# A change to a kernel

A Trainium2 kernel in raw Bass. Each change is traced through the code before it is run; then its result is given, and at the end why.

## The inputs

From the reference program:

~~~python
D_MODEL = 1024
BATCH = 1
SEQ = 256
DEPTH = 2
HEAD_DIM = 64
RET_HEADS = 4
FOX_HEADS = 4
RWKV_HEADS = 4
RET_W = RET_HEADS * HEAD_DIM
FOX_W = FOX_HEADS * HEAD_DIM
RWKV_W = RWKV_HEADS * HEAD_DIM
RET_CHUNK = 128
FOX_BLOCK = 128
ROPE_BASE = 10000.0
DECAY_LORA = 64
AAA_LORA = 64
GATE_LORA = 128
N_BRANCH = 3
D_FF = -(-(8 * D_MODEL) // (3 * 256)) * 256
NORM_EPS = 1e-6
RET_GN_EPS = 1e-5
RWKV_GN_EPS = 64e-5
RET_COLS = 4 * RET_W
FOX_COLS = 3 * FOX_W + FOX_HEADS
RWKV_COLS = 3 * RWKV_W + DECAY_LORA + AAA_LORA + GATE_LORA
GATE_COLS = N_BRANCH * D_MODEL
IN_COLS = RET_COLS + FOX_COLS + RWKV_COLS + GATE_COLS
GRID_W = 64
NQ_A = 4
NKV_A = 2
NQ_B = 4
NKV_B = 2
NH_C = 4
NQ_D = 4
NKV_D = 2
DIFF_DIM = HEAD_DIM // 2
BRANCH_W = 4 * HEAD_DIM
D_MIX = 4 * BRANCH_W
D_IN = (2 * NQ_A + 2 * NKV_A) * HEAD_DIM + (2 * NQ_B + 2 * NKV_B) * HEAD_DIM + 4 * NH_C * HEAD_DIM + (2 * NQ_D + 2 * NKV_D) * 2 * DIFF_DIM
Q_BLOCK = 128
WINDOW = 128
NA_KH = 8
NA_KW = 16
EPS = 1e-6
def setup_inputs(seed=0):
    out = dict(first_inputs(seed))
    for name, value in second_inputs(seed + 1).items():
        if name != "x":
            out[name + "_2"] = value
    return out
def setup_inputs(seed=0):
    import zlib
    import numpy as np
    out = dict(_drawn_inputs(seed))
    spreads = {}
    factors = {'ret_gn': 5.982,
     'fox_q_norm': 8.0,
     'fox_k_norm': 8.0,
     'rwkv_k_k': 8.0,
     'rwkv_k_a': 5.208,
     'rwkv_gn': 5.814,
     'norm_g_2': 6.055,
     'qn_a_2': 8.0,
     'kn_a_2': 8.0,
     'sink_b_2': 8.0,
     'rpb_c_2': 8.0,
     'lam_k1_2': 2.983,
     'lam_q2_2': 6.989,
     'lam_k2_2': 8.0,
     'subln_d_2': 8.0,
     'final_g_2': 2.783}
    for name, (base, spread) in spreads.items():
        noise = np.random.default_rng([zlib.crc32(name.encode()), seed]).standard_normal(out[name].shape)
        drawn = base * np.exp(spread * noise) if base else spread * noise
        out[name] = __import__('jax').numpy.asarray(drawn.astype(out[name].dtype))
    for name, factor in factors.items():
        out[name] = (out[name] * factor).astype(out[name].dtype)
    return out
~~~

## The kernel

This version passes the check below. Parts that the changes do not touch are left out, as marked.

~~~python
from contextlib import ExitStack
import numpy as np
import concourse.bass as bass
from concourse import mybir
F32 = mybir.dt.float32
F32R = mybir.dt.float32r
ALU = mybir.AluOpType
ACT = mybir.ActivationFunctionType
AX = mybir.AxisListType
P = 128
D = 1024
KT = D // P
S = 256
NT = S // P
DEPTH = 2
HD = 64
NH = 4
W4 = NH * HD
# ... lines 19 to 22 left out
CHUNK = 64
LEVELS = 6
RING = 6
# ... lines 26 to 49 left out
def constant_tables():
# ... lines 51 to 59 left out
    same = (j // CHUNK == i[None] // CHUNK)
    mid = j % CHUNK < CHUNK // 2
# ... lines 62 to 74 stand in the diff
        inv = (np.float32(10000.0) ** (-np.arange(n_half, dtype=np.float32) / np.float32(n_half))).astype(np.float32)
        ang = positions[:, None].astype(np.float32) * inv[None]
        c, s = np.cos(ang), np.sin(ang)
        return np.concatenate([c, c], 1), np.concatenate([-s, s], 1)
    def both(c, s, name):
# ... lines 80 to 100 left out
BRANCHES = [1, 0, 2]
# ... lines 102 to 114 left out
def put(ap, at, n):
    dims = [list(d) for d in ap.ap]
    dims.insert(at, [0, n])
    return bass.AP(tensor=ap.tensor, offset=ap.offset, ap=dims)
class Signal:
    def __init__(self, ctx, nc, name, per, step=1, credit=0):
        self.sem = ctx.enter_context(nc.semaphore(name)) if isinstance(name, str) else name
        self.per, self.step, self.credit = per, step, credit
    def after(self, layer, k):
        return self.sem, layer * (self.per * self.step) + (k + self.credit) * self.step
# ... lines 125 to 127 left out
def build(nc, x_in, w_in, w_fox, lora_w, p_all, w_out, w_gate_up, w_down, cols, vec1, mu, w_in2, w_out2,
          vec2, rpb, tables, out):
    with ExitStack() as ctx:
        def sb(name, shape):
            return ctx.enter_context(nc.sbuf_tensor(name, shape, F32))
        def sig(name, per, step=1, credit=0):
            return Signal(ctx, nc, name, per, step, credit)
        bank = [ctx.enter_context(nc.psum_tensor(f"bank{b}", [P, 512], F32)) for b in range(8)]
# ... lines 136 to 141 left out
        ring = sb("ring", [P, RING, 2048])
# ... lines 143 to 149 left out
        scratch = sb("scratch", [P, 14336])
        small = sb("small", [P, 512])
        tab, at = {}, 0
# ... lines 153 to 155 left out
        ident = tab["ident"]
# ... lines 157 to 162 left out
        gate = arena[:, 0:6144].rearrange("p (m s) -> p m s", m=24)
        rw = arena[:, 6144:8192].rearrange("p (t c) -> p t c", t=NT)
        z2 = arena[:, 0:NT * D_IN2].rearrange("p (t c) -> p t c", t=NT)
        def carve(base, *widths):
            got = []
            for w in widths:
                got.append(scratch[:, base:base + w])
                base += w
            return got
# ... lines 172 to 174 left out
        root = sb("root", [P, S])
# ... lines 176 to 182 left out
        in_high = [nc.alloc_sbuf_tensor_at(f"in_high{i}", [P, KT, 256], F32R, offset=ring_at + 8192 * (4 + i)) for i in range(2)]
        in_third = nc.alloc_sbuf_tensor_at("in_third", [P, KT, 256], F32R, offset=scratch_at + 4 * 2560)
        high2 = [(*in_high, in_third), (in_high[0], in_third, in_high[1])]
        in_low = [nc.alloc_sbuf_tensor_at(f"in_low{i}", [P, KT, 256], F32R, offset=ring_at + 8192 * i) for i in range(4)]
# ... lines 187 to 207 left out
        ring_in = [sig(f"ring_in{s}", U1[s], 16) for s in range(RING)]
# ... lines 209 to 217 left out
        in_hi = sig("in_high_done", 23)
        in_hi2 = goes_on(in_hi, G2)
        in_lo = sig("in_low_done", 23)
# ... lines 221 to 243 left out
        y_T = sig("y_T", 3)
# ... lines 245 to 279 left out
        rw_fc = sig("rw_fcopy", 1)
        rw_fd = sig("rw_fadd", 1)
        rw_fe = sig("rw_fexp", 1)
        rw_ep = sig("rw_ep", 1)
# ... lines 284 to 295 stand in the diff
        rt_qc = sig("rt_qc", 10)
        rt_ak = sig("rt_ak", 2)
# ... lines 298 to 313 stand in the diff
        mg = sig("merge_full", 12)
# ... lines 315 to 317 left out
        gt_n = sig("gates_scaled", 3)
# ... lines 319 to 350 left out
        passed = sig("passed", 0)
# ... lines 352 to 362 left out
        a_s = carve(10752, 1024)[0].rearrange("p (b c) -> p b c", b=2)
# ... lines 364 to 397 stand in the diff
        bias_raw = carve(4608, 2048)[0].rearrange("p (t h r c) -> p t h r c", t=NT, h=NH, r=4)
# ... lines 399 to 480 left out
        def _(pe):
# ... lines 482 to 512 left out
            def group(l, g):
                pe.wait_ge(*in_lo.after(l, g + 1))
                if g >= 4 and g % 2 == 0:
                    pe.wait_ge(*g_out.after(l, g - 2))
                for t in range(NT):
                    if g < PAIRED1:
                        last = half_pair(g, t, 2 * l)
                    else:
                        last = token_major(split_operands(g), bank[g % 4][:, t * 256:(t + 1) * 256], t)
                last.then_inc(g_full.sem, 1)
# ... lines 523 to 660 left out
            def rw_decay_sums(l):
                pe.wait_ge(*rw_lw.after(l, 1))
                for t in range(NT):
# ... lines 664 to 768 stand in the diff
                pe.wait_ge(*y_T.after(l, b + 1))
                s = SLOT1[23 + i]
                pe.wait_ge(*ring_in[s].after(l, SLOT1[:23 + i].count(s) + 1))
                w = ring[:, s, :].rearrange("p (k n) -> p k n", k=2)
# ... lines 773 to 1087 left out
        def _(act):
# ... lines 1089 to 1107 left out
            def in_split2(l, n):
                act.wait_ge(*ring_in2[n % 4].after(l, n // 4 + 1))
                f(high2[l][n % 3][:], ring[:, n % 4, :].rearrange("p (k n) -> p k n", k=KT), ACT.Copy).then_inc(in_hi2.sem, 1)
            def in_split(l, n, slots, done):
                act.wait_ge(*slots[n % 4].after(l, n // 4 + 1))
                f(in_high[n % 2][:], ring[:, n % 4, :].rearrange("p (k n) -> p k n", k=KT), ACT.Copy).then_inc(done.sem, 1)
# ... lines 1114 to 1120 stand in the diff
                if g == 0:
                    sums(2 * l)
                if g == 1:
                    act.wait_ge(*norms.root.after(2 * l, 1))
                b = bank[g % 4][:].rearrange("p (t c) -> p t c", t=2)
                if g < PAIRED1:
                    if g % 2:
                        to = rw[:, :, (g - 1) * 256:(g + 1) * 256] if g < 4 else rf[:, :, (g - 5) * 256:(g - 3) * 256]
                        for t in range(NT):
                            last = f(to[:, t], bank[(g - 1 + t) % 4][:], ACT.Copy, scale=rstd_x[:, t:t + 1])
                        last.then_inc(g_out.sem, 2)
                elif g < 11:
                    scaled(rf[:, :, (g - 4) * 256:(g - 3) * 256], b, rstd_x).then_inc(g_out.sem, 1)
# ... lines 1134 to 1140 stand in the diff
            def gate_tanh(l, i):
                act.wait_ge(*gt_n.after(l, i + 1))
                g_ = gate[:, 16 - 8 * i:24 - 8 * i, :]
                f(g_, g_, ACT.Tanh, scale=0.5).then_inc(gt.sem, 1)
            def y_copy(l, b, tp_s, to, from_bank, done, scale=1.0):
                act.wait_ge(*tp_s.after(l, b + 1))
                f(to, from_bank[:].rearrange("p (c s) -> p c s", c=2), ACT.Copy, scale=scale).then_inc(done.sem, 1)
# ... lines 1148 to 1171 left out
            for l in range(DEPTH):
# ... lines 1173 to 1191 left out
                f(w_g, bank[4][:], ACT.Copy).then_inc(rl_g.sem, 1)
# ... lines 1193 to 1195 left out
                f(w_ep, bank[5][:], ACT.Exp)
# ... lines 1197 to 1205 stand in the diff
                        act.wait_ge(*ret_tp.after(l, 2 * a + t + 1))
                        f(r_qkT[0:HD, a, :, t * P:(t + 1) * P], bank[4 + 2 * a + t][0:HD, :].rearrange("p (h s) -> p h s", h=NH),
                          ACT.Copy, scale=0.125 if a else 1.0).then_inc(ret_qk.sem, 1)
                act.wait_ge(*fox_x.after(l, 1))
                f(f_sp, f_sp, ACT.Exp)
                act.wait_ge(*rw_pre.after(l, 1))
                f(r_eg.rearrange("p (t c) -> p t c", t=NT), rf[:, :, 3 * W4:4 * W4], ACT.Tanh, scale=0.5).then_inc(ret_eg.sem, 1)
# ... lines 1213 to 1231 left out
                group(l, 13)
                copy(3)
# ... lines 1234 to 1264 stand in the diff
                y_copy(l, 2, y_tp, yT[:, 2], bank[4], y_T, 0.5)
                def high(part, it, half, use, used=None, pair=None):
                    act.wait_ge(*ring_in[3 * half + part].after(l, use + (FFN_BASE[3 * half + part] + 1)))
                    if used is not None:
                        act.wait_ge(*used)
                    f(w_split[part if pair is None else pair][:, 0, :], ring[:, 3 * half + part, :], ACT.Copy).then_inc(w_hi[part].sem, 1)
# ... lines 1271 to 1412 left out
        def _(dve):
            tt, ts, cp, red = nc.vector.tensor_tensor, nc.vector.tensor_scalar, nc.vector.tensor_copy, nc.vector.tensor_reduce
            stt, rec = nc.vector.scalar_tensor_tensor, nc.vector.reciprocal
# ... lines 1416 to 1445 left out
            def in_split2(l, n):
                dve.wait_ge(*in_hi2.after(l, n + 1))
                tt(in_low[n % 4][:], ring[:, n % 4, :].rearrange("p (k n) -> p k n", k=KT), high2[l][n % 3][:].bitcast(F32),
                   ALU.subtract).then_inc(in_lo2.sem, 1)
            def half_split2(l, n, half):
                dve.wait_ge(*in_hi2.after(l, n + 1))
                k = slice(4 * half, 4 * half + 4)
                last = tt(in_low[n % 4][:, k, :], ring[:, n % 4, :].rearrange("p (k n) -> p k n", k=KT)[:, k, :],
# ... lines 1454 to 1459 stand in the diff
                   ALU.subtract).then_inc(low.sem, 1)
            def rope(dst, t1, t2, src, heads, name, half):
                c, s = (tab[f"rope_{name}_{k}"].rearrange("p (t c) -> p t c", t=NT) for k in "cs")
# ... lines 1463 to 1477 left out
            def centre(dst, src, n, mean):
                red(mean, src, AX.X, ALU.add)
                fence()
                ts(mean, mean, 1.0 / HD, None, ALU.mult)
                fence()
                tt(dst, src, put(mean, 2, HD), ALU.subtract)
                fence()
            def attention(l, a, i0, n_items, comps, mask, sink=False, splits={}, between={}, causal=False, mixing={}):
                for n in range(n_items):
                    i = i0 + n
                    dve.wait_ge(*a.sc.after(l, i + 1))
                    src = bank[4 + n % 2][:]
                    w = seen(1, causal).stop
                    if mask is not None:
# ... lines 1492 to 1496 left out
                        src = a_s[:, n % 2, :]
# ... lines 1498 to 1502 left out
                    src = src.rearrange("p (t s) -> p t s", t=NT)
# ... lines 1504 to 1549 left out
            for l in range(DEPTH):
# ... lines 1551 to 1598 left out
                kk8 = w_kk.rearrange("p (g c) -> p g c", c=HD)
# ... lines 1600 to 1620 left out
                tt(heads(rows4(w_bon)), heads(v_), put(st[:, 64:72].rearrange("p (t h) -> p t h", t=NT), 3, HD), ALU.mult)
                dve.wait_ge(*rw_cum.after(l, 1))
# ... lines 1623 to 1638 stand in the diff
                fq = rf[:, :, FOX0:FOX0 + 2 * W4]
# ... lines 1640 to 1675 left out
                normalise(psum_[:, 0:8]).then_inc(y_ready.sem, 1)
# ... lines 1677 to 1687 stand in the diff
# ... lines 1688 to 1690 left out
                    src = bank[(23 + n) % 4][:].rearrange("p (f s) -> p f s", f=2)
                    g_, acc = (gate[:, 8 * c + 2 * f2:8 * c + 2 * f2 + 2, :] for c in (b, BRANCHES[0]))
                    if i == 0:
                        stt(g_, g_, 1.0, src, ALU.add, ALU.mult).then_inc(mg_out.sem, 1)
                        return
                    m = m_tmp[:, n % 2, :].rearrange("p (f s) -> p f s", f=2)
# ... lines 1697 to 1772 stand in the diff
                    dve.wait_ge(*rt_yrs.after(l, t + 1))
                    tt(y4, y4, put(s4, 2, HD), ALU.mult)
# ... lines 1775 to 1912 left out
                rope(q_rot, q_t1, q_t2, qk6(2560), 6, "half", 16).then_inc(b_rot.sem, 1)
# ... lines 1914 to 1951 left out
        def _(pool):
# ... lines 1953 to 1967 left out
            for l in range(DEPTH):
# ... lines 1969 to 1971 left out
# ... lines 1972 to 1990 stand in the diff
                norm(2 * l + 2)
            near = tab["near"].rearrange("p (t r c) -> p t r c", t=NT, r=4)
# ... lines 1993 to 2009 left out
        return np.concatenate([a[n].reshape(DEPTH, w) for n, w in zip(names, widths)], axis=1)
# ... lines 2011 to 2019 left out
        return np.concatenate([np.stack(halves, axis=1), by_columns(w, starts[paired:])], axis=1)
# ... lines 2021 to 2066 left out
~~~

## The check

Each version is built for the chip and then run in the instruction-level simulator with its race detector on. The run must end, and the outputs must be finite and agree with the reference within bounds. A version can fail by a data race, a semaphore race, a deadlock, NaN or inf, wrong values, a read of memory that it has not written, or a refusal by the build. The simulator fills memory that was never written with NaN and refuses most reads of bytes that still belong to an earlier tile.

## Change 1, to the kernel above

~~~diff
--- before.py
+++ after.py
@@ -62,13 +62,14 @@
     t["cum"] = same * ((j <= i[None]) * 1.0 - mid)
     t["sel"] = np.stack([(i // CHUNK == c) & ((i % CHUNK < CHUNK // 2) == m)
                          for c in range(2) for m in (True, False)], 1) * 1.0
-    strict, incl = same * (j < i[None]), same * (j <= i[None])
-    t["rmask"] = np.concatenate([strict, incl, strict, incl], 1)
+    m, c = j % CHUNK, np.arange(CHUNK)[None]
+    t["rmask"] = np.concatenate([m < c, m <= c], 1) * 1.0
+    t["id2"] = (m == c) * 1.0
     lev = []
     for l in range(LEVELS):
         s = 1 << l
-        lev.append((j // (2 * s) == i[None] // (2 * s)) & (j // s % 2 == 1) & (i[None] // s % 2 == 0))
-    t["lev0t"] = lev[0].T
+        lev.append((m // (2 * s) == c // (2 * s)) & (m // s % 2 == 1) & (c // s % 2 == 0))
+        lev.append((m // (2 * s) == c // (2 * s)) & (m // s % 2 == 0) & (c // s % 2 == 1))
     t["lev"] = np.concatenate(lev, 1)
     pos = np.arange(S, dtype=np.float32)
     def rope(n_half, positions):
@@ -284,12 +285,11 @@
         rw_cx = sig("rw_cx", 1)
         rw_ex = sig("rw_ex", 1)
         rw_pre = sig("rw_pre", 1)
-        rt_tp = sig("rt_tp", 8)
-        rt_T = sig("rt_T", 8)
-        rt_mat = sig("rt_mat", 8)
-        rt_msk = sig("rt_msk", 8)
-        rt_a = sig("rt_a", 2)
-        rt_t0 = sig("rt_t0", 2)
+        rt_tp = sig("rt_tp", 4)
+        rt_T = sig("rt_T", 4)
+        rt_mat = sig("rt_mat", 4)
+        rt_at = sig("rt_at", 2)
+        rt_msk = sig("rt_msk", 2)
         rt_p = sig("rt_p", 10)
         rt_pc = sig("rt_pc", 10)
         rt_q = sig("rt_q", 10)
@@ -298,16 +298,13 @@
         rt_akc = sig("rt_akc", 2)
         rt_tx = sig("rt_tx", 2)
         rt_txc = sig("rt_txc", 2)
-        rt_zz = sig("rt_zz", 2)
-        rt_vz = sig("rt_vz", 2)
         rt_rq = sig("rt_rq", 2)
         rt_rqc = sig("rt_rqc", 2)
-        rt_g = sig("rt_g", 2)
-        rt_gc = sig("rt_gc", 2)
         rt_h = sig("rt_h", 2)
         rt_hc = sig("rt_hc", 2)
         rt_s = sig("rt_s", 3)
         rt_sm = sig("rt_sm", 2)
+        rt_yc = sig("rt_yc", 2)
         rt_y = sig("rt_y", 2)
         rt_ysq = sig("rt_ysq", 2)
         rt_yrs = sig("rt_yrs", 2)
@@ -364,34 +361,41 @@
         a_p = carve(11776, 1024)[0].rearrange("p (b c) -> p b c", b=2)
         a_pt = carve(12800, 1024)[0].rearrange("p (b c) -> p b c", b=2)
         a_y = carve(13824, 512)[0]
-        mats = scratch[:, 0:2048].rearrange("p (h c) -> p h c", h=NH)
+        m_ka = carve(0, 512)[0].rearrange("p (o i c) -> p o i c", o=2, i=2)
+        m_at = carve(512, 512)[0].rearrange("p (o a i c) -> p o a i c", o=2, a=2, i=2)
         lo, w_ex, w_t1, w_t2 = carve(0, 512, 512, 512, 512)
-        m_t, m_tt, m_p = (a.rearrange("p (h c) -> p h c", h=NH) for a in carve(2048, 512, 512, 512))
+        m_tt, m_pr = (carve(b, 512)[0].rearrange("p (s a i c) -> p s a i c", s=2, a=2, i=2) for b in (2048, 3072))
         w_ep, w_em, w_lw = carve(2048, 512, 512, 512)
         m_tz = carve(3584, 512)[0].rearrange("p (h c) -> p h c", h=NH)
         w_a = carve(3584, 512)[0]
         w_lw_a = carve(3072, 1024)[0]
-        m_g = carve(4096, 512)[0].rearrange("p (h c) -> p h c", h=NH)
+        m_g, m_rq = (a.rearrange("p (c i d) -> p c i d", c=2, i=2) for a in carve(4096, 256, 256))
         w_b = carve(4096, 512)[0]
-        m_h = carve(4608, 512)[0].rearrange("p (h c v) -> p h c v", h=NH, c=2)
+        m_h = carve(4608, 256)[0].rearrange("p (c i v) -> p c i v", c=2, i=2)
         w_kk = carve(4608, 512)[0]
-        m_art = carve(5120, 1024)[0].rearrange("p (h c) -> p h c", h=NH)
+        m_art = carve(5120, 512)[0].rearrange("p (i a s) -> p i a s", i=2, a=2)
         w_lT = carve(5120, 768)[0].rearrange("p (a s) -> p a s", a=3)
-        m_bT, m_kT = (a.rearrange("p (h c) -> p h c", h=NH) for a in carve(6144, 512, 512))
+        m_bk = carve(6144, 512)[0].rearrange("p (a i s) -> p a i s", a=2, i=2)
         w_g = carve(7168, 512)[0]
         w_bon = carve(7680, 512)[0]
         w_rt = carve(8192, 512)[0]
         w_mu = carve(9728, 1024)[0]
-        w_x = carve(8704, 1024)[0].rearrange("p (t h c) -> p t h c", t=NT, h=NH)
-        w_bt, w_kt = carve(9728, 512, 512)
-        m_s = carve(10752, 768)[0].rearrange("p (n h v) -> p n h v", n=3, h=NH)
+        w_x = carve(8704, 1024)[0].rearrange("p (t a h c) -> p t a h c", t=NT, a=2, h=NH)
+        w_kt = carve(10240, 512)[0]
         w_y, w_c2 = carve(11520, 512, 256)
         w_f3 = st[:, 424:488]
-        w_fs = w_f3[:, 0:32].rearrange("p (n h c) -> p n h c", n=NT, h=NH)
-        w_fe = w_f3[:, 32:44].rearrange("p (n h) -> p n h", n=3)
-        kept = sb("kept", [P, 2560])
-        m_zz, m_bz, m_vz = (kept[:, i * 512:(i + 1) * 512].rearrange("p (h c v) -> p h c v", h=NH, c=2) for i in range(3))
-        m_rq = kept[0:HD, 1536:2560].rearrange("p (h c s) -> p h c s", h=NH, c=2)
+        w_fs = w_f3[:, 0:16].rearrange("p (n i c) -> p n i c", n=NT, i=2)
+        w_fe = w_f3[:, 32:38].rearrange("p (n i) -> p n i", n=3)
+        kept = sb("kept", [P, 1792])
+        m_s = kept[:, 0:768].rearrange("p (n i v) -> p n i v", n=3, i=2)
+        m_bb = kept[:, 768:1792].rearrange("p (t a i o c) -> p t a i o c", t=NT, a=2, i=2, o=2)
+        w_bt = m_bb[:, :, 1]
+        def rows_of(half):
+            return slice(half * HD, half * HD + HD)
+        corners = [(0, 0), (1, 0), (0, 1), (1, 1)]
+        def head_cols(t, i, o=0, n=HD):
+            c = t * W4 + (2 * i + o) * HD
+            return slice(c, c + n)
         q_rot = carve(0, 768)[0].rearrange("p (t h c) -> p t h c", t=NT, h=6)
         q_t1 = carve(768, 768)[0].rearrange("p (t h c) -> p t h c", t=NT, h=6)
         q_T, k_T = (a.rearrange("p (h s) -> p h s", h=2) for a in carve(1536, 512, 512))
@@ -664,105 +668,147 @@
                     last = mm(bank[5][:, t * W4:(t + 1) * W4], tab["cum"], w_lw[:, t * W4:(t + 1) * W4], start=True, stop=True)
                 last.then_inc(rw_cum.sem, 1)
                 for t in range(NT):
-                    for h in range(NH):
-                        c = (t * NH + h) * 4
-                        last = mm(bank[6][0:HD, c:c + 4], w_lw[:, t * W4 + h * HD:t * W4 + (h + 1) * HD], tab["sel"],
-                                  start=True, stop=True)
+                    for i in range(2):
+                        c = (t * 2 + i) * 4
+                        last = mm(bank[6][:, c:c + 4], w_lw[:, head_cols(t, i, n=P)], tab["sel"], start=True, stop=True)
                 last.then_inc(rw_fs.sem, 1)
             def rt_transposes(l, t):
                 if t == 0:
                     pe.wait_ge(*rw_pre.after(l, 1))
                     pe.wait_ge(*y_ready.after(l, 2))
                 else:
-                    pe.wait_ge(*rt_ysq.after(l, t))
+                    pe.wait_ge(*rt_yc.after(l, t))
+                pe.sem_inc(passed.sem, 1)
+                for i in range(2):
+                    tp(bank[4][:, i * S:i * S + P], w_x[:, t, 0, 2 * i:2 * i + 2].rearrange("p h c -> p (h c)"), ident)
+                    last = tp(bank[4][:, i * S + P:i * S + S], w_rt[:, head_cols(t, i, n=P)], ident)
+                last.then_inc(rt_tp.sem, 1)
+                for i in range(2):
+                    tp(bank[5][:, i * P:(i + 1) * P], w_bt[:, t, i].rearrange("p o c -> p (o c)"), ident)
+                    last = tp(bank[5][:, S + i * P:S + (i + 1) * P], w_kt[:, head_cols(t, i, n=P)], ident)
+                last.then_inc(rt_tp.sem, 1)
+            def rt_matrices(l, t):
+                pe.wait_ge(*rt_T.after(l, 2 * t + 2))
+                if t == 0:
+                    pe.wait_ge(*y_T.after(l, 2))
+                else:
                     pe.wait_ge(*rt_s.after(l, 2))
-                    pe.wait_ge(*rt_hc.after(l, t))
-                pe.sem_inc(passed.sem, 1)
-                for h in range(NH):
-                    b = bank[4 + h // 2]
-                    c = (h % 2) * S
-                    tp(b[0:HD, c:c + P], w_x[:, t, h, 0:HD], ident)
-                    last = tp(b[0:HD, c + P:c + 2 * P], w_rt[:, t * W4 + h * HD:t * W4 + (h + 1) * HD], ident)
-                    if h % 2:
-                        last.then_inc(rt_tp.sem, 1)
-                for i, s in enumerate((w_bt, w_kt)):
-                    if t == 0:
-                        pe.wait_ge(*y_T.after(l, i + 1))
-                    for h in range(NH):
-                        last = tp(bank[6 + i][0:HD, h * P:(h + 1) * P], s[:, t * W4 + h * HD:t * W4 + (h + 1) * HD], ident)
-                    last.then_inc(rt_tp.sem, 1)
-            def rt_matrices(l, t):
-                pe.wait_ge(*rt_T.after(l, 4 * t + 4))
-                for h in range(NH):
-                    mm(bank[4 + h][:, 0:S], m_kT[0:HD, h, :], m_art[0:HD, h, :], start=True, stop=True)
-                    mm(bank[4 + h][:, S:2 * S], m_bT[0:HD, h, :], m_art[0:HD, h, :], start=True, stop=True)\
-                        .then_inc(rt_mat.sem, 1)
-                pe.wait_ge(*rt_msk.after(l, 4 * t + 1))
-                for h in range(NH):
-                    last = mm(bank[4][:, h * P:(h + 1) * P], m_art[0:HD, h, 0:P], m_bT[0:HD, h, :], start=True, stop=True)
-                last.then_inc(rt_a.sem, 1)
+                def a_(i, o, c):
+                    return m_art[rows_of(o), i, 0, rows_of(c)]
+                def ar(i, o, c):
+                    return m_art[rows_of(o), i, :, rows_of(c)]
+                def bk(a, i, o, c):
+                    return m_bk[rows_of(o), a, i, rows_of(c)]
+                def wide(b, o, c, at):
+                    return bank[b + o][rows_of(c), at:at + P].rearrange("p (a s) -> p a s", a=2)
+                for i in range(2):
+                    for o, c in corners:
+                        at = S + i * HD
+                        mm(bank[4 + o][rows_of(c ^ o), at:at + HD], a_(i, o, c), bk(0, i, o, c), start=True, stop=True)
+                for i in range(2):
+                    for o, c in corners:
+                        last = mm(wide(4, o, c, i * P), bk(0, i, o, c), ar(i, o, c), start=True, stop=True)
+                last.then_inc(rt_mat.sem, 1)
+                for i in range(2):
+                    for o, c in corners:
+                        mm(bank[6 + o][rows_of(c ^ o), i * HD:(i + 1) * HD], bk(0, i, o, c), a_(i, o, c), start=True, stop=True)
+                for i in range(2):
+                    for o, c in corners:
+                        at = P + i * HD
+                        mm(bank[6 + o][rows_of(c), at:at + HD], a_(i, o, c), bk(0, i, o, c), start=True, stop=True)
+                for i in range(2):
+                    for o, c in corners:
+                        last = mm(wide(6, o, c, S + i * P), bk(1, i, o, c), ar(i, o, c), start=True, stop=True)
+                last.then_inc(rt_mat.sem, 1)
             def rt_level_p(l, t, v):
-                pe.wait_ge(*rt_t0.after(l, t + 1))
                 if v == 1:
-                    pe.wait_ge(*rt_msk.after(l, 4 * t + 4))
-                if v > 1:
+                    pe.wait_ge(*rt_msk.after(l, t + 1))
+                    pe.wait_ge(*rt_at.after(l, t + 1))
+                else:
                     pe.wait_ge(*rt_qc.after(l, 5 * t + v - 1))
-                for h in range(NH):
-                    last = mm(bank[5][:, h * P:(h + 1) * P], mats[:, h, S:S + P], m_t[:, h, :], start=True, stop=True)
+                for i in range(2):
+                    if v < LEVELS - 1:
+                        for o, c in corners:
+                            w = c ^ o
+                            mm(bank[6 + w][rows_of(c), i * HD:(i + 1) * HD], m_at[rows_of(w), o, 0, i], m_tt[rows_of(w), c, 0, i],
+                               start=True, stop=True)
+                    for o, c in corners:
+                        w = c ^ o
+                        last = mm(bank[6 + c][rows_of(w), P + i * HD:P + (i + 1) * HD], m_at[rows_of(c), o, 1, i],
+                                  m_tt[rows_of(c), w, 1, i], start=True, stop=True)
                 last.then_inc(rt_p.sem, 1)
             def rt_level_q(l, t, v):
                 pe.wait_ge(*rt_pc.after(l, 5 * t + v))
-                for h in range(NH):
+                for i in range(2):
                     if v < LEVELS - 1:
-                        mm(bank[6][:, h * P:(h + 1) * P], m_tt[:, h, :], m_p[:, h, :], start=True, stop=True)
-                    last = mm(bank[7][:, h * P:(h + 1) * P], m_p[:, h, :], m_tt[:, h, :], start=True, stop=True)
+                        for o, c in corners:
+                            w = c ^ o
+                            mm(bank[4 + c][rows_of(w), i * HD:(i + 1) * HD], m_tt[rows_of(c), w, 1, i], m_pr[rows_of(c), w, 0, i],
+                               start=True, stop=True)
+                    for o, c in corners:
+                        w = c ^ o
+                        last = mm(bank[4 + w][rows_of(c), P + i * HD:P + (i + 1) * HD], m_tt[rows_of(w), c, 0, i],
+                                  m_pr[rows_of(w), c, 1, i], start=True, stop=True)
                 last.then_inc(rt_q.sem, 1)
+            def v_rows(t, i, o, c):
+                return rw[rows_of(c), t, 2 * W4 + (2 * i + o) * HD:2 * W4 + (2 * i + o + 1) * HD]
             def rt_ak_v(l, t):
-                for h in range(NH):
-                    last = mm(bank[4][:, h * HD:(h + 1) * HD], mats[:, h, 0:P], rw[:, t, 2 * W4 + h * HD:2 * W4 + (h + 1) * HD],
-                              start=True, stop=True)
+                for i in range(2):
+                    for c, o in corners:
+                        h = 2 * i + o
+                        last = mm(bank[6 + c][rows_of(c), h * HD:(h + 1) * HD], m_ka[rows_of(c), o, i, 0:HD], v_rows(t, i, o, c),
+                                  start=True, stop=True)
                 last.then_inc(rt_ak.sem, 1)
             def rt_solve(l, t):
                 pe.wait_ge(*rt_akc.after(l, t + 1))
                 pe.wait_ge(*rt_qc.after(l, 5 * t + 5))
-                for h in range(NH):
-                    last = mm(bank[5][:, h * P:(h + 1) * P], m_tt[:, h, :], w_x[:, t, h, :], start=True, stop=True)
+                for i in range(2):
+                    for c, o in corners:
+                        h = 2 * i + o
+                        last = mm(bank[4 + c][rows_of(c), h * P:(h + 1) * P].rearrange("p (a c) -> p a c", a=2),
+                                  m_tt[rows_of(c), c ^ o, 1, i], w_x[rows_of(c), t, :, h, :],
+                                  start=True, stop=True)
                 last.then_inc(rt_tx.sem, 1)
             def rt_chunk_terms(l, t):
                 pe.wait_ge(*rt_txc.after(l, t + 1))
-                for h in range(NH):
-                    last = mm(bank[6][0:HD, h * P:(h + 1) * P], m_tz[:, h, 0:HD], mats[:, h, 3 * P:4 * P], start=True, stop=True)
+                for i in range(2):
+                    for o, c in corners:
+                        mm(bank[4 + c][rows_of(o), i * HD:(i + 1) * HD], w_bt[rows_of(c), t, i, o], m_tz[rows_of(c), 2 * i + o, HD:P],
+                           start=True, stop=False)
+                    for o, c in corners:
+                        last = mm(bank[4 + c][rows_of(o), i * HD:(i + 1) * HD], w_kt[rows_of(c), head_cols(t, i, o)], v_rows(t, i, o, c),
+                                  start=False, stop=True)
+                last.then_inc(rt_h.sem, 1)
+                for i in range(2):
+                    for o, c in corners:
+                        last = mm(bank[6 + c][rows_of(o), i * P:(i + 1) * P].rearrange("p (a c) -> p a c", a=2),
+                                  m_tz[rows_of(c), 2 * i + o, 0:HD], m_bb[rows_of(c), t, :, i, o],
+                                  start=True, stop=True)
                 last.then_inc(rt_rq.sem, 1)
-                pe.wait_ge(*rt_vz.after(l, t + 1))
-                for h in range(NH):
-                    last = mm(bank[4][0:HD, h * P:(h + 1) * P], m_tz[:, h, 0:HD], m_bz[:, h], start=True, stop=True)
-                last.then_inc(rt_g.sem, 1)
-                pe.wait_ge(*rt_zz.after(l, t + 1))
-                for h in range(NH):
-                    c = slice(t * W4 + h * HD, t * W4 + (h + 1) * HD)
-                    mm(bank[5][0:HD, h * P:(h + 1) * P], w_bt[:, c], m_zz[:, h], start=True, stop=False)
-                    last = mm(bank[5][0:HD, h * P:(h + 1) * P], w_kt[:, c], m_vz[:, h], start=False, stop=True)
-                last.then_inc(rt_h.sem, 1)
             def rt_state(l, n):
                 pe.wait_ge(*rt_s.after(l, n))
-                pe.wait_ge(*rt_gc.after(l, n // 2 + 1))
                 pe.wait_ge(*rt_rqc.after(l, n // 2 + 1))
                 pe.sem_inc(passed.sem, 1)
-                for h in range(NH):
-                    last = mm(bank[6][0:HD, h * HD:(h + 1) * HD], m_g[0:HD, h, (n % 2) * HD:(n % 2 + 1) * HD],
-                              m_s[0:HD, n - 1, h, :], start=True, stop=True)
+                for i in range(2):
+                    for o in range(2):
+                        last = mm(bank[6][rows_of(o), S + i * HD:S + (i + 1) * HD], m_g[:, n % 2, i], m_s[:, n - 1, i, rows_of(o)],
+                                  start=True, stop=True)
                 last.then_inc(rt_sm.sem, 1)
             def rt_output(l, t):
                 pe.wait_ge(*rt_rqc.after(l, t + 1))
                 pe.wait_ge(*rt_s.after(l, 2 * t + 1))
-                for h in range(NH):
-                    o = bank[7][:, h * HD:(h + 1) * HD]
-                    v = rw[:, t, 2 * W4 + h * HD:2 * W4 + (h + 1) * HD]
-                    mm(o, mats[:, h, 3 * P:4 * P], m_tz[:, h, HD:P], start=True, stop=False)
-                    mm(o, mats[:, h, P:2 * P], v, start=False, stop=False)
-                    if t == 1:
-                        mm(o, m_rq[:, h, 0, :], m_s[0:HD, 1, h, :], start=False, stop=False)
-                    last = mm(o, m_rq[:, h, 1, :], m_s[0:HD, 2 * t, h, :], start=False, stop=True)
+                pe.wait_ge(*rt_hc.after(l, t + 1))
+                for i in range(2):
+                    for c in range(2):
+                        if 2 * t + c:
+                            mm(bank[4 + c][rows_of(c), i * P:(i + 1) * P], m_rq[:, c, i], m_s[:, 2 * t + c - 1, i], start=True, stop=False)
+                    for o in range(2):
+                        h = 2 * i + o
+                        y_ = [bank[4 + c][rows_of(c), h * HD:(h + 1) * HD] for c in range(2)]
+                        for c in range(2):
+                            mm(y_[c], m_bb[rows_of(c), t, 0, i, o], m_tz[rows_of(c), h, HD:P], start=2 * t + c == 0, stop=False)
+                        for c in range(2):
+                            last = mm(y_[c], m_ka[rows_of(c), o, i, HD:P], v_rows(t, i, o, c), start=False, stop=o == 1 or 2 * t + c == 0)
                 last.then_inc(rt_y.sem, 1)
             def merge(l, i, blocks=range(4)):
                 b = BRANCHES[i]
@@ -1114,7 +1160,7 @@
             def fetch_x(l, saved, back):
                 act.wait_ge(*saved.after(l, 1))
                 act.dma_start(x[:], x_kept).then_inc(back.sem, 16)
-            def group(l, g):
+            def group(l, g, split=True):
                 act.wait_ge(*g_full.after(l, g + 1))
                 if g < 11:
                     in_split(l, g + 2, ring_in, in_hi)
@@ -1134,7 +1180,7 @@
                 else:
                     m = 2 * GATE_ORDER[g - 11]
                     f(gate[:, m:m + 2, :], b, ACT.Copy).then_inc(g_out.sem, 1)
-                if 11 <= g < 21:
+                if 11 <= g < 21 and split:
                     in_split(l, g + 2, ring_in, in_hi)
                 if g == 22:
                     fetch_x(l, x_saved, x_back)
@@ -1197,9 +1243,9 @@
                 f(w_em, bank[5][:], ACT.Exp, scale=-1.0)
                 f(w_ex, w_t1, ACT.Exp).then_inc(rw_ex.sem, 1)
                 act.wait_ge(*rw_fs.after(l, 1))
-                f(w_f3[0:HD, 0:32], bank[6][0:HD, 0:32], ACT.Copy).then_inc(rw_fc.sem, 1)
+                f(w_f3[:, 0:16], bank[6][:, 0:16], ACT.Copy).then_inc(rw_fc.sem, 1)
                 act.wait_ge(*rw_fd.after(l, 1))
-                f(w_fe[0:HD], w_fe[0:HD], ACT.Exp).then_inc(rw_fe.sem, 1)
+                f(w_fe, w_fe, ACT.Exp).then_inc(rw_fe.sem, 1)
                 group(l, 9)
                 for a in range(2):
                     for t in range(NT):
@@ -1234,31 +1280,45 @@
                 y_copy(l, 0, y_tp, yT[:, 0], bank[6], y_T, 0.25)
                 y_copy(l, 1, y_tp, yT[:, 1], bank[7], y_T, 0.5)
                 for t in range(NT):
-                    for h2 in range(2):
-                        act.wait_ge(*rt_tp.after(l, 4 * t + h2 + 1))
-                        f(m_art[0:HD, 2 * h2:2 * h2 + 2, :], bank[4 + h2][0:HD, :].rearrange("p (h c) -> p h c", h=2), ACT.Copy)\
-                            .then_inc(rt_T.sem, 1)
-                    for i, m in enumerate((m_bT, m_kT)):
-                        act.wait_ge(*rt_tp.after(l, 4 * t + 3 + i))
-                        f(m[0:HD], bank[6 + i][0:HD, :].rearrange("p (h c) -> p h c", h=NH), ACT.Copy).then_inc(rt_T.sem, 1)
+                    for i, to in enumerate((m_art, m_bk)):
+                        act.wait_ge(*rt_tp.after(l, 2 * t + i + 1))
+                        f(to, bank[4 + i][:].rearrange("p (a b s) -> p a b s", a=2, b=2), ACT.Copy).then_inc(rt_T.sem, 1)
                     if t == 0:
                         group(l, 14)
+                    act.wait_ge(*rt_mat.after(l, 2 * t + 2))
+                    for o in range(2):
+                        last = f(m_at[:, o], bank[6 + o][:, 0:S].rearrange("p (a i c) -> p a i c", a=2, i=2), ACT.Copy)
+                    last.then_inc(rt_at.sem, 1)
+                    if t == 0:
                         group(l, 15)
+                        group(l, 16)
                         gate_tanh(l, 0)
-                        group(l, 16)
-                        group(l, 17)
+                        group(l, 17, split=False)
                     else:
                         group(l, 19)
                         group(l, 20)
                         gate_tanh(l, 1)
                         group(l, 21)
                     act.wait_ge(*rt_ak.after(l, t + 1))
-                    f(w_x[:, t, :, HD:P], bank[4][:, 0:W4].rearrange("p (h v) -> p h v", h=NH), ACT.Copy)\
-                        .then_inc(rt_akc.sem, 1)
-                    if t == 1:
+                    for c in range(2):
+                        last = f(w_x[rows_of(c), t, 1], bank[6 + c][rows_of(c), 0:W4].rearrange("p (h v) -> p h v", h=NH), ACT.Copy)
+                    last.then_inc(rt_akc.sem, 1)
+                    if t == 0:
+                        in_split(l, 19, ring_in, in_hi)
+                    else:
                         group(l, 22)
                     act.wait_ge(*rt_tx.after(l, t + 1))
-                    f(m_tz, bank[5][:].rearrange("p (h c) -> p h c", h=NH), ACT.Copy).then_inc(rt_txc.sem, 1)
+                    for c in range(2):
+                        last = f(m_tz[rows_of(c)], bank[4 + c][rows_of(c), :].rearrange("p (h c) -> p h c", h=NH), ACT.Copy)
+                    last.then_inc(rt_txc.sem, 1)
+                    act.wait_ge(*rt_h.after(l, t + 1))
+                    for c in range(2):
+                        last = f(m_h[:, c], bank[4 + c][:, 0:P].rearrange("p (i v) -> p i v", i=2), ACT.Copy)
+                    last.then_inc(rt_hc.sem, 1)
+                    act.wait_ge(*rt_y.after(l, t + 1))
+                    for c in range(2):
+                        last = f(w_y[rows_of(c), t * W4:(t + 1) * W4], bank[4 + c][rows_of(c), 0:W4], ACT.Copy)
+                    last.then_inc(rt_yc.sem, 1)
                     if t == 0:
                         group(l, 18)
                 gate_tanh(l, 2)
@@ -1454,6 +1514,13 @@
                           high2[l][n % 3][:, k, :].bitcast(F32), ALU.subtract)
                 if half:
                     last.then_inc(in_lo2.sem, 1)
+            def half_split(l, n, half):
+                dve.wait_ge(*in_hi.after(l, n + 1))
+                k = slice(4 * half, 4 * half + 4)
+                last = tt(in_low[n % 4][:, k, :], ring[:, n % 4, :].rearrange("p (k n) -> p k n", k=KT)[:, k, :],
+                          in_high[n % 2][:, k, :].bitcast(F32), ALU.subtract)
+                if half:
+                    last.then_inc(in_lo.sem, 1)
             def in_split(l, n, high, low):
                 dve.wait_ge(*high.after(l, n + 1))
                 tt(in_low[n % 4][:], ring[:, n % 4, :].rearrange("p (k n) -> p k n", k=KT), in_high[n % 2][:].bitcast(F32),
@@ -1623,16 +1690,17 @@
                 tt(w_t1, bank[5][:], w_lw, ALU.subtract).then_inc(rw_cx.sem, 1)
                 in_split(l, 10, in_hi, in_lo)
                 dve.wait_ge(*rw_fc.after(l, 1))
-                fs = w_fs[0:HD]
-                tt(w_fe[0:HD, 0], fs[:, 0, :, 1], fs[:, 0, :, 2], ALU.add)
-                tt(w_fe[0:HD, 1], fs[:, 0, :, 3], fs[:, 1, :, 0], ALU.add)
-                tt(w_fe[0:HD, 2], fs[:, 1, :, 1], fs[:, 1, :, 2], ALU.add).then_inc(rw_fd.sem, 1)
+                fs = w_fs
+                tt(w_fe[:, 0], fs[:, 0, :, 1], fs[:, 0, :, 2], ALU.add)
+                tt(w_fe[:, 1], fs[:, 0, :, 3], fs[:, 1, :, 0], ALU.add)
+                tt(w_fe[:, 2], fs[:, 1, :, 1], fs[:, 1, :, 2], ALU.add).then_inc(rw_fd.sem, 1)
                 dve.wait_ge(*rw_ex.after(l, 1))
                 tt(rows4(w_rt), r_, rows4(w_ep), ALU.mult)
                 for t in range(NT):
-                    stt(w_x[:, t, :, 0:HD], kk8[:, 4 * t:4 * t + 4], -1.0, w_ex.rearrange("p (g c) -> p g c", c=HD)[:, 4 * t:4 * t + 4],
+                    stt(w_x[:, t, 0], kk8[:, 4 * t:4 * t + 4], -1.0, w_ex.rearrange("p (g c) -> p g c", c=HD)[:, 4 * t:4 * t + 4],
                         ALU.mult, ALU.mult)
-                tt(w_bt, w_b, w_em, ALU.mult)
+                for t in range(NT):
+                    tt(w_bt[:, t], *(v[:, t * W4:(t + 1) * W4].rearrange("p (i o c) -> p i o c", i=2, o=2) for v in (w_b, w_em)), ALU.mult)
                 tt(rows4(w_kt), k_, rows4(w_em), ALU.mult).then_inc(rw_pre.sem, 1)
                 in_split(l, 11, in_hi, in_lo)
                 dve.wait_ge(*g_out.after(l, 10))
@@ -1677,11 +1745,14 @@
                 in_split(l, 15, in_hi, in_lo)
                 def four(ap):
                     return ap.rearrange("p (h c) -> p h c", h=NH)
-                def gate_scale(l, i):
+                def gate_scale(l, i, half):
                     dve.wait_ge(*g_out.after(l, 15 + 4 * i))
-                    g_ = gate[:, 16 - 8 * i:24 - 8 * i, :]
-                    tt(g_, g_, put(root[:], 1, 8), ALU.mult).then_inc(gt_n.sem, 1)
-                lev = [tab["lev"][:, v * P:(v + 1) * P] for v in range(LEVELS)]
+                    g_ = gate[:, 16 - 8 * i + 4 * half:20 - 8 * i + 4 * half, :]
+                    last = tt(g_, g_, put(root[:], 1, 4), ALU.mult)
+                    if half:
+                        last.then_inc(gt_n.sem, 1)
+                lev = [tab["lev"][:, v * P:(v + 1) * P].rearrange("p (a c) -> p a c", a=2) for v in range(LEVELS)]
+                strict_incl, id2 = tab["rmask"], tab["id2"]
                 def merged(n):
                     i, f2 = divmod(n, 4)
                     b = BRANCHES[i]
@@ -1697,76 +1768,89 @@
                     stt(m, g_, 1.0, src, ALU.add, ALU.mult)
                     fence()
                     tt(acc if i == 1 else mT[:, 2 * f2:2 * f2 + 2, :], acc, m, ALU.add).then_inc(mg_out.sem, 1)
-                slots = ({1: lambda: gate_scale(l, 0), 2: lambda: in_split(l, 17, in_hi, in_lo), 4: lambda: in_split(l, 18, in_hi, in_lo)},
-                         {1: lambda: in_split(l, 21, in_hi, in_lo), 2: lambda: gate_scale(l, 1), 3: lambda: in_split(l, 22, in_hi, in_lo)})
+                after_p = ({1: lambda: half_split(l, 16, 1), 2: lambda: half_split(l, 17, 0), 3: lambda: gate_scale(l, 0, 1),
+                            4: lambda: half_split(l, 18, 0)},
+                           {2: lambda: half_split(l, 21, 1), 3: lambda: gate_scale(l, 1, 1), 4: lambda: half_split(l, 22, 1)})
+                after_q = ({1: lambda: gate_scale(l, 0, 0), 2: lambda: half_split(l, 17, 1), 4: lambda: half_split(l, 18, 1)},
+                           {1: lambda: half_split(l, 21, 0), 2: lambda: gate_scale(l, 1, 0), 3: lambda: half_split(l, 22, 0)})
                 for t in range(NT):
                     if t == 1:
                         in_split(l, 20, in_hi, in_lo)
-                    for h in range(NH):
-                        dve.wait_ge(*rt_mat.after(l, 4 * t + h + 1))
-                        tt(mats[:, h, :], bank[4 + h][:], tab["rmask"], ALU.mult).then_inc(rt_msk.sem, 1)
-                    dve.wait_ge(*rt_a.after(l, t + 1))
-                    tt(m_t, four(bank[4][:]), put(lev[0], 1, NH), ALU.mult)
+                    dve.wait_ge(*rt_mat.after(l, 2 * t + 1))
+                    for o, c in corners:
+                        w = rows_of(c ^ o)
+                        tt(m_tt[w, c, 0], bank[4 + o][w, S:S + P].rearrange("p (i c) -> p i c", i=2), put(lev[0][w, 0], 1, 2), ALU.mult)
+                    bk_ar = [bank[4 + o][:].rearrange("p (b i a c) -> p b i a c", b=2, i=2, a=2) for o in range(2)]
+                    for o, c in corners:
+                        w = rows_of(c)
+                        tt(m_tt[w, c ^ o, 1], bk_ar[o][w, 0, :, 0], put(lev[0][w, 1], 1, 2), ALU.mult)
                     fence()
-                    tt(m_tt, mats[:, :, S:S + P], put(tab["lev0t"], 1, NH), ALU.mult)
-                    fence()
-                    tt(m_t, m_t, put(ident, 1, NH), ALU.add)
-                    tt(m_tt, m_tt, put(ident, 1, NH), ALU.add).then_inc(rt_t0.sem, 1)
+                    eight = m_tt.rearrange("p s a i c -> p (s a i) c")
+                    tt(eight, eight, put(id2, 1, 8), ALU.add)
+                    dve.wait_ge(*rt_at.after(l, t + 1))
+                    for o in range(2):
+                        tt(m_ka[:, o], bank[6 + o][:, S:2 * S].rearrange("p (i c) -> p i c", i=2), put(strict_incl, 1, 2), ALU.mult)
+                        last = tt(m_bb[:, t, 0, :, o], bk_ar[o][:, 0, :, 1], put(strict_incl[:, HD:P], 1, 2), ALU.mult)
+                    last.then_inc(rt_msk.sem, 1)
                     if t == 0:
-                        in_split(l, 16, in_hi, in_lo)
+                        half_split(l, 16, 0)
                     for v in range(1, LEVELS):
+                        kinds = slice(0 if v < LEVELS - 1 else 1, 2)
+                        both = [[b[:, 0:S].rearrange("p (a i c) -> p a i c", a=2, i=2)[:, kinds] for b in bank[4 + n:6 + n]] for n in (2, 0)]
                         dve.wait_ge(*rt_p.after(l, 5 * t + v))
-                        tt(m_p, four(bank[5][:]), put(lev[v], 1, NH), ALU.mult).then_inc(rt_pc.sem, 1)
-                        if v in slots[t]:
-                            slots[t][v]()
+                        for s in range(2):
+                            last = tt(m_pr[:, s, kinds], both[0][s], put(lev[v][:, kinds], 2, 2), ALU.mult)
+                        last.then_inc(rt_pc.sem, 1)
+                        if v in after_p[t]:
+                            after_p[t][v]()
                         dve.wait_ge(*rt_q.after(l, 5 * t + v))
-                        if v < LEVELS - 1:
-                            tt(m_t, m_t, four(bank[6][:]), ALU.add)
-                        tt(m_tt, m_tt, four(bank[7][:]), ALU.add).then_inc(rt_qc.sem, 1)
-                    dve.wait_ge(*rt_txc.after(l, t + 1))
-                    for c in range(2):
-                        q = slice(c * CHUNK, (c + 1) * CHUNK)
-                        last = cp(m_zz[q, :, c, :], m_tz[q, :, HD:P])
-                    last.then_inc(rt_zz.sem, 1)
-                    if t == 1:
+                        for s in range(2):
+                            last = tt(m_tt[:, s, kinds], m_tt[:, s, kinds], both[1][s], ALU.add)
+                        last.then_inc(rt_qc.sem, 1)
+                        if v in after_q[t]:
+                            after_q[t][v]()
+                    if t == 0:
+                        in_split(l, 19, in_hi, in_lo)
+                    else:
                         merged(0)
+                    def state(n, source):
+                        for o in range(2):
+                            w = rows_of(o)
+                            last = tt(m_s[w, n, :, w], source[w], put(w_fe[w, n], 2, HD), ALU.mult)
+                        last.then_inc(rt_s.sem, 1)
+                    if t == 0:
+                        dve.wait_ge(*rt_hc.after(l, 1))
+                        dve.wait_ge(*rw_fe.after(l, 1))
+                        state(0, m_h[:, 0])
                     dve.wait_ge(*rt_rq.after(l, t + 1))
                     for c in range(2):
-                        q = slice(c * CHUNK, (c + 1) * CHUNK)
-                        last = tt(m_rq[:, :, c, q], four(bank[6][0:HD, :])[:, :, q], m_art[0:HD, :, P + c * CHUNK:P + (c + 1) * CHUNK], ALU.add)
+                        src = bank[6 + c][:, 0:S].rearrange("p (i a c) -> p i a c", i=2, a=2)
+                        tt(m_rq[:, c], src[:, :, 0], m_art[:, :, 1, rows_of(c)], ALU.add)
+                        last = tt(m_g[:, c], src[:, :, 1], put(id2, 1, 2), ALU.add)
                     last.then_inc(rt_rqc.sem, 1)
-                    dve.wait_ge(*rt_g.after(l, t + 1))
-                    tt(m_g[0:HD].rearrange("p h (c v) -> p (h c) v", c=2), bank[4][0:HD, :].rearrange("p (g v) -> p g v", v=HD),
-                       put(ident[0:HD, 0:HD], 1, 8), ALU.add).then_inc(rt_gc.sem, 1)
-                    dve.wait_ge(*rt_h.after(l, t + 1))
-                    cp(m_h[0:HD], bank[5][0:HD, :].rearrange("p (h c v) -> p h c v", h=NH, c=2)).then_inc(rt_hc.sem, 1)
-                    fence()
-                    def state(n, source):
-                        tt(m_s[0:HD, n], source, put(w_fe[0:HD, n], 2, HD), ALU.mult).then_inc(rt_s.sem, 1)
                     def state_step(n, c):
+                        dve.wait_ge(*rt_hc.after(l, n // 2 + 1))
                         dve.wait_ge(*rt_sm.after(l, n))
-                        a = w_c2[0:HD].rearrange("p (h v) -> p h v", h=NH)
-                        tt(a, bank[6][0:HD, 0:W4].rearrange("p (h v) -> p h v", h=NH), m_h[0:HD, :, c, :], ALU.add)
+                        a = w_c2[:, 0:P].rearrange("p (i v) -> p i v", i=2)
+                        tt(a, bank[6][:, S:S + P].rearrange("p (i v) -> p i v", i=2), m_h[:, c], ALU.add)
                         fence()
                         state(n, a)
                     if t == 0:
-                        dve.wait_ge(*rw_fe.after(l, 1))
-                        state(0, m_h[0:HD, :, 0, :])
-                        in_split(l, 19, in_hi, in_lo)
                         state_step(1, 1)
                     else:
                         merged(1)
                         state_step(2, 0)
                         merged(2)
-                        gate_scale(l, 2)
+                        gate_scale(l, 2, 0)
+                        gate_scale(l, 2, 1)
                     fence()
-                    dve.wait_ge(*rt_y.after(l, t + 1))
+                    dve.wait_ge(*rt_yc.after(l, t + 1))
                     y = w_y[:, t * W4:(t + 1) * W4]
                     y4 = y.rearrange("p (h c) -> p h c", h=NH)
                     c4 = w_c2.rearrange("p (h c) -> p h c", h=NH)
                     s4 = st[:, 72 + 8 * t:76 + 8 * t]
                     r4 = st[:, 88 + 8 * t:92 + 8 * t]
-                    centre(y4, bank[7][:, 0:W4].rearrange("p (h c) -> p h c", h=NH), 4, r4)
+                    centre(y4, y4, 4, r4)
                     head_sums(c4, y4, r4).then_inc(rt_ysq.sem, 1)
                     if t == 1:
                         merged(3)
@@ -1972,19 +2056,7 @@
                 inverse_root(st[:, 16:32], st[:, 0:16], 1.0 / HD, 1e-6, fox_rstd)
                 pool.wait_ge(*ret_var.after(l, 1))
                 inverse_root(st[:, 40:48], st[:, 32:40], 1.0 / HD, 1e-5, ret_rstd)
-                pool.wait_ge(*rw_pre.after(l, 1))
                 for t in range(NT):
-                    if t:
-                        pool.wait_ge(*rt_h.after(l, t))
-                    pool.sem_inc(passed.sem, 1)
-                    pool.drain()
-                    for c in range(2):
-                        q = slice(c * CHUNK, (c + 1) * CHUNK)
-                        nc.gpsimd.tensor_copy(m_bz[q, :, c, :], w_bt[q, t * W4:(t + 1) * W4].rearrange("p (h v) -> p h v", h=NH))
-                        last = nc.gpsimd.tensor_copy(m_vz[q, :, c, :], rw[q, t, 2 * W4:3 * W4].rearrange("p (h v) -> p h v", h=NH))
-                    pool.drain()
-                    last = nc.gpsimd.memset(small[0:1, 8:9], 0.0)
-                    last.then_inc(rt_vz.sem, 1)
                     pool.wait_ge(*rt_ysq.after(l, t + 1))
                     inverse_root(st[:, 72 + 8 * t:76 + 8 * t], st[:, 88 + 8 * t:92 + 8 * t], 1.0 / HD, 64e-5, rt_yrs)
                 norm(2 * l + 1)
~~~

### Trace

1. Hunks in order.
 - Tables: `rmask` becomes [128,128], `id2` is new, and `lev` holds two 64-wide masks per level (768 columns).
 - Signals: counts fall. `rt_a`, `rt_t0`, `rt_zz`, `rt_vz`, `rt_g`, `rt_gc` go; `rt_at` and `rt_yc` come.
 - Carves: `m_ka` 0-512, `m_at` 512-1024, `m_tt` 2048-2560, `m_pr` 3072-3584, `m_g`/`m_rq` 4096-4608, `m_h` 4608-4864, `m_art` 5120-5632, `m_bk` 6144-6656. `m_s` and `w_bt` move into `kept`.
 - PE: 64x64 products replace 128-wide ones, on banks 4-7.
 - ACT: copies of `m_at`, `m_h` and `w_y`; split 19 moves.
 - DVE: half splits, new masks, levels and state.
 - Pool: the `m_bz`/`m_vz` copies and `rt_vz` go.

2. Tables and shapes. `m` is j%64 and `c` is 0..63. `[m < c, m <= c]` is 64+64 = 128 columns. `lev[v]` views 128 columns as (a=2, c=64), and 6x128 = 768. For v=5, `kinds` is slice(1,2): `put(lev[v][:, kinds], 2, 2)` gives [128,1,2,64], the shape of `m_pr[:, s, kinds]`. `kept` needs 768 + 2·2·2·2·64 = 1792, as declared.

3. Transposes. Bank 4 holds (i, x/r, s), copied to `m_art` "(i a s)". Bank 5 holds (b/k, i, s), copied to `m_bk` "(a i s)". Head parity o then lies on partitions 64o. For t=0, banks 6 and 7 are first written in `rt_matrices`, behind `y_T.after(l, 2)`. For t=1, banks 4 and 5 wait on `rt_yc.after(l, 1)`, and bank 6 on `rt_s` 2, which follows DVE's read of the state product.

4. Do row tiles meet in one PSUM bank and quadrant? The Trainium skill's page on PSUM says writes from different row tiles to one bank x quadrant collide. Matrices: bank 4+o or 6+o, operands on rows o. Level p, kind 0: bank 6+w, operands on rows w; kind 1: bank 6+c, rows c. Level q: bank 4+c with rows c, and bank 4+w with rows w. `rt_ak_v`, solve and chunk terms: bank +c, rows c. So in these a bank sees only one row half. State and the first output product use K=128, whose rows overlap each half, so those are not separate row tiles of one mode.

5. Level algebra for o=1, c=0, so w=1. T lies in `m_tt[rows 1, 0, 0]`, written from `bank[4+1][w, S:...]`; its transpose lies in `m_tt[rows 0, 1, 1]`. Level p multiplies `m_at[rows 1, 1, 0]` (A transposed) by T into bank 7 rows 0, read as `m_pr[rows 0, 1, 0]`. Level q forms T·P in bank 4 rows 1, added to slot 0, rows 1. Kind 1 forms T^T·mask(A^T T^T) in bank 5 rows 0, added to slot 1, rows 0. Both give T2·A21·T1. v=5 updates only kind 1, which is all the solve reads.

6. ACT against DVE on banks 6 and 7: ACT reads columns 0:256 after `rt_mat` 2t+2, while DVE wants 256:512 for `m_ka`. Different bytes of a bank still collide, but `dve.wait_ge(*rt_at.after(l, t + 1))` stands before that read. DVE's earlier reads touch banks 4 and 5, finished at `rt_mat` 2t+1. Level p then waits for both `rt_msk` and `rt_at`.

7. Written bits. In the chunk terms, i=0 starts four distinct bank/half pairs, then accumulates on them. i=1 clears those bits only after i=0 is complete. In output, chunk 0 of t=0 opens each head alone: start with `m_bb`, finish with `m_ka`. The other chunks start 128 columns and add both heads before the next i starts.

8. State. `m_s[w, n, :, w]` fills only diagonal blocks, while `m_g` and `m_rq` contract all 128 rows. Are the off-diagonal blocks zero? No printed line zeroes `kept`. The old `m_zz`, `m_bz` and `m_vz` also filled only their diagonal chunk blocks and were read whole, and they covered `kept` 0:1536, which contains the new 0:768. The deciding initialisation is left out, but the old reads required zeros at these offsets. `m_g` has `id2` added on both halves, matching the old identity. States 2t+c-1 match the old 0, 1 and 2.

9. State waits. `state(0)` has `rt_hc` 1 and `rw_fe`. Steps 1 and 2 wait `rt_hc` 1 and 2 and `rt_sm` 1 and 2. Output waits `rt_rqc`, `rt_s` 2t+1 and `rt_hc`, so ACT's reads of banks 4 and 5 precede the overwrite. `w_y` is written by ACT after `rt_y`; DVE centres it after `rt_yc`, with fences between dependent steps.

10. Splits. in_hi increments run 16, 17, 18 (groups 14-16), 19 (after the ak copy), 20 (group 18). `in_high[1]` is overwritten by 19 only after ACT has waited for group 17's `g_full`. `in_low[n%4]` is safe because `in_hi` n+1 follows group n-2. Each half pair increments once, with its second half.

11. Deadlock? The PE call order is left out and unchanged. Old completion points were: 16 before p1, 17 after p2, 18 after p4, 21 after p1, 22 after p3. New ones: 16 after p1, 17 after q2, 18 after q4, 21 after p2, 22 after p4. A PE group between the p and q of the next level closes in every case; an earlier group would block. The printed lines do not decide this. ACT's new `rt_y` wait before group 18 is harmless to PE group 18, which waits for `g_out` 15 and `in_lo` 19. Group 20 needs split 20, which already followed the first output.

12. `rt_ak_v` now writes banks 6 and 7 with no wait of its own. After q5 it is safe, because q5 waited for `rt_pc` 5, and the solve then waits `rt_akc`. Between p5 and q5 it would clobber the products. Its place is not printed. Banks 4 and 5 hold q5 results after q5, so banks 6 and 7 are the free ones there.

13. Pool removal. The waits that go are `rw_pre`, `rt_h` and the increment `rt_vz`; no printed reader of `rt_vz` remains. `w_bt` reaches PE through `rw_pre`. The dropped `passed` increment has no printed waiter.

14. Weighing: no printed line yields a fault. The riskiest new access is the ACT/DVE sharing of banks 6 and 7, closed by the `rt_at` wait. Residual risk is a deadlock or clobber from the unseen PE order, then an unzeroed `m_s`. The forecast is a pass.

Verdict before the run: it passes the check (chance of passing: 77 in 100).

### Result

The version passed the check. It also gave the right result on a Trainium2 chip.

## Why change 1 passed

A near version failed with a data race:

~~~text
PsumBankConflict: PSUM bank conflict (core 0): DVE READ(bank6) and the earlier PE WRITE(bank6) both use PSUM bank 6, partitions 0-31, and nothing orders them: the earlier instruction is PE instruction #670 and engine DVE is only synchronized with PE instructions through #657.
Prior Instruction I-1172 :  PE Matmult out=[dt.float32@bank6_set+192:[[512, 64], [1, 64]]] in=[dt.float32@scratch_set+6272:[[14336, 64], [1, 64]], dt.float32@scratch_set+5376:[[14336, 64], [1, 64]]] start_tensor_calc=True stop_tensor_calc=True tile_size=(64, 64) tile_position=(0, 0) 
[cut]
~~~

From that version to this one (the hunks that bear on the fault; 3 others are left out):

~~~diff
--- before.py
+++ after.py
@@ -706,5 +705,5 @@
                     for o, c in corners:
                         at = S + i * HD
-                        mm(bank[6 + o][rows_of(c ^ o), at:at + HD], a_(i, o, c), bk(0, i, o, c), start=True, stop=True)
+                        mm(bank[4 + o][rows_of(c ^ o), at:at + HD], a_(i, o, c), bk(0, i, o, c), start=True, stop=True)
                 for i in range(2):
                     for o, c in corners:
@@ -717,13 +716,12 @@
                     for o, c in corners:
                         at = P + i * HD
-                        last = mm(bank[6 + o][rows_of(c), at:at + HD], a_(i, o, c), bk(0, i, o, c), start=True, stop=True)
-                last.then_inc(rt_mat.sem, 1)
+                        mm(bank[6 + o][rows_of(c), at:at + HD], a_(i, o, c), bk(0, i, o, c), start=True, stop=True)
                 for i in range(2):
                     for o, c in corners:
-                        last = mm(wide(4, o, c, S + i * P), bk(1, i, o, c), ar(i, o, c), start=True, stop=True)
+                        last = mm(wide(6, o, c, S + i * P), bk(1, i, o, c), ar(i, o, c), start=True, stop=True)
                 last.then_inc(rt_mat.sem, 1)
             def rt_level_p(l, t, v):
                 if v == 1:
-                    pe.wait_ge(*rt_t0.after(l, t + 1))
+                    pe.wait_ge(*rt_msk.after(l, t + 1))
                     pe.wait_ge(*rt_at.after(l, t + 1))
                 else:
@@ -1290,5 +1286,5 @@
                     if t == 0:
                         group(l, 14)
-                    act.wait_ge(*rt_mat.after(l, 3 * t + 2))
+                    act.wait_ge(*rt_mat.after(l, 2 * t + 2))
                     for o in range(2):
                         last = f(m_at[:, o], bank[6 + o][:, 0:S].rearrange("p (a i c) -> p a i c", a=2, i=2), ACT.Copy)
@@ -1781,8 +1777,8 @@
                     if t == 1:
                         in_split(l, 20, in_hi, in_lo)
-                    dve.wait_ge(*rt_mat.after(l, 3 * t + 1))
+                    dve.wait_ge(*rt_mat.after(l, 2 * t + 1))
                     for o, c in corners:
                         w = rows_of(c ^ o)
-                        tt(m_tt[w, c, 0], bank[6 + o][w, S:S + P].rearrange("p (i c) -> p i c", i=2), put(lev[0][w, 0], 1, 2), ALU.mult)
+                        tt(m_tt[w, c, 0], bank[4 + o][w, S:S + P].rearrange("p (i c) -> p i c", i=2), put(lev[0][w, 0], 1, 2), ALU.mult)
                     bk_ar = [bank[4 + o][:].rearrange("p (b i a c) -> p b i a c", b=2, i=2, a=2) for o in range(2)]
                     for o, c in corners:
@@ -1791,8 +1787,8 @@
                     fence()
                     eight = m_tt.rearrange("p s a i c -> p (s a i) c")
-                    tt(eight, eight, put(id2, 1, 8), ALU.add).then_inc(rt_t0.sem, 1)
-                    dve.wait_ge(*rt_mat.after(l, 3 * t + 3))
+                    tt(eight, eight, put(id2, 1, 8), ALU.add)
+                    dve.wait_ge(*rt_at.after(l, t + 1))
                     for o in range(2):
-                        tt(m_ka[:, o], bank[4 + o][:, S:2 * S].rearrange("p (i c) -> p i c", i=2), put(strict_incl, 1, 2), ALU.mult)
+                        tt(m_ka[:, o], bank[6 + o][:, S:2 * S].rearrange("p (i c) -> p i c", i=2), put(strict_incl, 1, 2), ALU.mult)
                         last = tt(m_bb[:, t, 0, :, o], bk_ar[o][:, 0, :, 1], put(strict_incl[:, HD:P], 1, 2), ALU.mult)
                     last.then_inc(rt_msk.sem, 1)
~~~

The easiest place to break was the handover of banks 4 to 7 in `rt_matrices`. The first `rt_mat` increment covers only products in banks 4 and 5. PE then fills banks 6 and 7 with no further wait, while DVE, released by `rt_mat.after(l, 2 * t + 1)`, reads only `bank[4 + o]`. DVE first touches `bank[6 + o]` after `dve.wait_ge(*rt_at.after(l, t + 1))`. ACT signals that only after waiting for `rt_mat` 2t+2 and finishing its own copies. Level p returns to banks 6 and 7 behind `rt_msk` and `rt_at`.

The near version put the level-0 source in `bank[6 + o]` at column S and let DVE read it after `rt_mat` 3t+1. PE was already issuing the next group into the same bank. The message shows this: the unordered write is `bank6_set+192`, that is P + HD for i=1, o=0, c=0, with operands at 5376 (`m_art`) and 6272 (`m_bk`). DVE's columns 256 to 383 are disjoint from that write, so bytes did not save it.

The Trainium skill's PSUM page gives the deciding rule: two engines on one bank and quadrant at once collide, whatever the columns. Moving that product to `bank[4 + o]`, and the `bk(1, i, o, c)` products from `wide(4, ...)` to `wide(6, ...)`, separates the banks. The chip run of this version was right; no chip run of the near version is shown.

The trace in hindsight. The forecast was right. Step 6 decided it: it places DVE's early reads in banks 4 and 5 and holds the `m_ka` read behind `rt_at`. It names ACT against DVE; the near version failed with PE against DVE in the same bank, and the same bank split and wait close both. Step 11 overstates one clause, that a PE group earlier than between the p and q of the next level would block. Split 16 is finished after p1 without waiting for q1, so a group between p1 and q1 closes too, and so does group 17 placed directly after q2. The forecast did not depend on that clause. Step 8 (zeros in `kept`), step 11 (PE group placement) and step 12 (place of `rt_ak_v`) rested on left-out lines. The pass settles them: no deadlock, no NaN from the state's off-diagonal blocks, and no clobbered products appeared.

To carry over. When products are regrouped so that one engine starts reading PSUM after a partial-progress semaphore, list the banks and quadrants the producer still writes after that increment and check that the reader touches none of them, even at other columns, before a later wait that covers those writes.
